# A change to a kernel

A Trainium2 kernel in raw Bass. Each change is traced through the code before it is run; then its result is given, and at the end why.

## The inputs

From the reference program:

~~~python
D_MODEL = 2048
BATCH = 1
SEQ = 256
DEPTH = 1
DEC_BATCH = 8
DEC_SEQ = 8
PAST_LEN = 2048
PAGE_SIZE = 128
RWKV_WIDTH = D_MODEL // 2
HEAD_DIM = 64
N_HEADS = RWKV_WIDTH // HEAD_DIM
POOL_WIDTH = D_MODEL // 2
POOL_WINDOWS = (2, 4, 8, 16)
N_POOL_GROUPS = len(POOL_WINDOWS)
POOL_GROUP = POOL_WIDTH // N_POOL_GROUPS
POOL_BUF = max(POOL_WINDOWS) - 1
PLE_DIM = 256
DECAY_RANK = max(32, int(round(1.8 * D_MODEL ** 0.5 / 32)) * 32)
AAA_RANK = max(32, int(round(1.8 * D_MODEL ** 0.5 / 32)) * 32)
MV_RANK = max(32, int(round(1.3 * D_MODEL ** 0.5 / 32)) * 32)
N_BRANCH = 2
IN_COLS = 4 * RWKV_WIDTH + 2 * POOL_WIDTH + N_BRANCH * D_MODEL
RMS_EPS = 1e-6
GN_EPS = 64e-5
DECAY_SCALE = 0.606531
kernel_name = "rwkv7_pool_gated_hybrid_step"
_drawn_inputs = setup_inputs
def setup_inputs(seed: int = 0) -> dict:
    key = jax.random.key(seed)
    ks = iter(jax.random.split(key, 48))
    nrm = lambda shape, s: jax.random.normal(next(ks), shape, jnp.float32) * s
    uni = lambda shape: jax.random.uniform(next(ks), shape, jnp.float32)
    L, R, P, D = DEPTH, RWKV_WIDTH, POOL_WIDTH, D_MODEL
    return {
        "x_prompt": nrm((BATCH, SEQ, D), 1.0),
        "x_sample": nrm((DEC_BATCH, DEC_SEQ, D), 1.0),
        "state_wkv": nrm((L, DEC_BATCH, N_HEADS, HEAD_DIM, HEAD_DIM), 0.3),
        "state_shift": nrm((L, DEC_BATCH, D), 1.0),
        "state_pool": nrm((L, DEC_BATCH, POOL_BUF, P), 1.0),
        "p_prompt": nrm((L, BATCH, SEQ, PLE_DIM), 1.0),
        "p_sample": nrm((L, DEC_BATCH, DEC_SEQ, PLE_DIM), 1.0),
        "norm_pre": 1.0 + nrm((L, D), 0.05),
        "norm_post": 1.0 + nrm((L, D), 0.05),
        "w_in": nrm((L, D, IN_COLS), D ** -0.5),
        "mu_rkv": uni((L, 3, R)),
        "mu_lora": uni((L, 3, D)),
        "w0": nrm((L, R), 1.0),
        "w1": nrm((L, D, DECAY_RANK), D ** -0.5),
        "w2": nrm((L, DECAY_RANK, R), 0.5 * DECAY_RANK ** -0.5),
        "a0": nrm((L, R), 0.1),
        "a1": nrm((L, D, AAA_RANK), D ** -0.5),
        "a2": nrm((L, AAA_RANK, R), 0.5 * AAA_RANK ** -0.5),
        "v0": nrm((L - 1, R), 0.1),
        "v1": nrm((L - 1, D, MV_RANK), D ** -0.5),
        "v2": nrm((L - 1, MV_RANK, R), 0.5 * MV_RANK ** -0.5),
        "k_k": 0.85 + nrm((L, R), 0.05),
        "k_a": 1.0 + nrm((L, R), 0.05),
        "r_k": nrm((L, R), 0.1),
        "ln_w": 1.0 + nrm((L, R), 0.05),
        "ln_b": nrm((L, R), 0.01),
        "pool_w": nrm((L, N_POOL_GROUPS, POOL_GROUP, POOL_GROUP), POOL_GROUP ** -0.5),
        "pool_scale": 1.0 + nrm((L, P), 0.05),
        "w_branch": nrm((L, N_BRANCH, R, D), R ** -0.5),
        "w_out": nrm((L, D, D), D ** -0.5),
        "w_ple": nrm((L, PLE_DIM, D), PLE_DIM ** -0.5),
        "w_ple_gate": nrm((L, D, D), D ** -0.5),
    }
def setup_inputs(seed=0):
    import zlib
    import numpy as np
    out = dict(_drawn_inputs(seed))
    spreads = {}
    factors = {'k_k': 19.081, 'ln_b': 21.841, 'pool_scale': 2.856, 'ln_w': 4.417}
    for name, (base, spread) in spreads.items():
        noise = np.random.default_rng([zlib.crc32(name.encode()), seed]).standard_normal(out[name].shape)
        drawn = base * np.exp(spread * noise) if base else spread * noise
        out[name] = __import__('jax').numpy.asarray(drawn.astype(out[name].dtype))
    for name, factor in factors.items():
        out[name] = (out[name] * factor).astype(out[name].dtype)
    return out
~~~

## The kernel

This version passes the check below. Parts that the changes do not touch are left out, as marked.

~~~python
from contextlib import ExitStack
import numpy as np
import concourse.bass as bass
from concourse import mybir
F32 = mybir.dt.float32
F32R = mybir.dt.float32r
BF16 = mybir.dt.bfloat16
ALU = mybir.AluOpType
ACT = mybir.ActivationFunctionType
ds = bass.ds
P = 128
D = 2048
# ... lines 13 to 15 left out
HD = 64
TP = 256
NB = 8
TB = 8
T = TP + NB * TB
TS = T + NB
C = 64
BLK = 32
G = T // C
# ... lines 25 to 52 left out
TILES_STEP = 6
ACC_STEP = 4 - TILES_STEP
# ... lines 55 to 119 left out
def build(nc, x_prompt, x_sample, state_wkv, state_shift, state_pool, p_prompt, p_sample, norm_pre, norm_post,
# ... lines 121 to 123 left out
    with ExitStack() as ctx:
# ... lines 125 to 158 left out
        vS = r1.take("vS", [P, T])
# ... lines 160 to 181 left out
        aBD = r1.take("aBD", [P, G, 2, C])
        bBD = r1.take("bBD", [P, G, 2, C])
        kBD = r1.take("kBD", [P, G, 2, C])
        vBD = r1.take("vBD", [P, G, 2, C])
        ABD = r1.take("ABD", [P, G, 2, C])
        AKBD = r1.take("AKBD", [P, G, 2, C])
        YBD = r1.take("YBD", [P, G, 2, C])
        BtBD = r1.take("BtBD", [P, GP, 2, C])
        KtBD = r1.take("KtBD", [P, GP, 2, C])
        VtBD = r1.take("VtBD", [P, G, 2, C])
        ZaBD = r1.take("ZaBD", [P, 2, C])
        EndBD = r1.take("EndBD", [P, 2, C])
        S0T = r1.take("S0T", [P, NB, P])
# ... lines 195 to 214 left out
        Vs = r1.take("Vs", [P, G, C])
# ... lines 216 to 222 left out
        tails = r1.take("tails", [P, 2, C])
        xpB = at(used["sq"][0], "xpB", [P, NB, C])
# ... lines 225 to 315 left out
        end = max(b for _, b in used.values())
        room = (nc.sbuf_usable_end if not callable(nc.sbuf_usable_end) else nc.sbuf_usable_end())
        assert base + 4 * end <= room, (base + 4 * end, room)
        assert used["S0n"][0] >= used["xw"][1] and used["S0n"][1] <= used["hT"][0]
        assert used["pt"][1] <= used["hl"][1] and used["la1"][1] <= used["gp"][1]
        acc = [ctx.enter_context(nc.psum_tensor(f"acc{i}", [P, 512], F32)) for i in range(2)]
        B01, B23, B45 = [ctx.enter_context(nc.psum_tensor(f"wide{i}", [P, 1024], F32)) for i in range(3)]
# ... lines 323 to 333 stand in the diff
            x1h_ready g3_ready yt_ps par_ready chain h_rows h_split kk_ps kk_rn rk_ready kkn_ready rh_ready rk_ps
            bv_ready score_ps ark_ready t_ps t_ready m_ps rhs_ps rhs_ready u_ps u_ready
            s_ps xpb_ready mean_ps mixed pyb_ps ybl_ready mb_ready ml_ready o2_ready x1l_ready g3m yo_ready raw0 raw1
            raw2 raw3 dve_step waits""".split():
            sems[name] = ctx.enter_context(nc.semaphore(name))
        s = sems
        def cfs(name):
            a, b = CF[name]
            return cf[:, a:b]
# ... lines 343 to 345 left out
        ident, istk, ones2, meand = [cfs(n) for n in ("ident", "istk", "ones2", "meand")]
        def half(q):
            return slice(HD * q, HD * q + HD)
        def grp(t):
            return t[:, :].rearrange("p (g c) -> p g c", g=G)
        def flat(t, g):
            return t[:, g].rearrange("p h c -> p (h c)")
        def tok(g):
            return slice(C * g, C * g + C)
# ... lines 355 to 362 left out
        def _(sp):
            def load(view, k0, col, count, j, free=True):
                slot = j % SLOTS
                if free:
# ... lines 367 to 370 left out
            def load_tiles(cols, count, free):
                for n, col in enumerate(cols):
                    for h in range(2):
                        j = 2 * n + h
                        load(w_in_v, KC * h, col, count, j, free=free or j >= SLOTS)
# ... lines 376 to 386 left out
            load_tiles((COL_K, COL_R, COL_V, COL_G), 0, free=False)
# ... lines 388 to 432 left out
        def _(pool):
            gp_ = nc.gpsimd
            def wait_alone(name, value):
                pool.wait_ge(s[name], value)
                pool.sem_inc(s["waits"], 1)
            gp_.memset(zsh[:, 0:1], 0.0).then_inc(s["filled"], 1)
            gp_.memset(stat[:, 2:4], 1.0).then_inc(s["filled"], 1)
            def pair_params(q):
                gp_.tensor_copy(cur_p[:, :], par[:, :].rearrange("p (n q) -> p n q", q=PAIRS)[:, :, ds(q, 1)]
                                .rearrange("p n q -> p (n q)")).then_inc(s["cur_p_ready"], 1)
            def main_params(r):
                gp_.tensor_copy(cur_m[:, :], par[:, :].rearrange("p (n q) -> p n q", q=PAIRS)[:, :, ds(r, 1)]
                                .rearrange("p n q -> p (n q)")).then_inc(s["cur_m_ready"], 1)
            def pair_loads(q):
                pool.dma_start(lw2[:, :], w2[0][:, ds(q * P, P)]).then_inc(s["lw2_in"], 16)
                pool.dma_start(la2[:, :], a2[0][:, ds(q * P, P)]).then_inc(s["lw2_in"], 16)
                for h in range(2):
                    head = state_wkv[0].rearrange("b h i j -> i b h j")[:, :, ds(q * 2 + h, 1), :].rearrange("i b h j -> i b (h j)")
                    for jb in range(2):
                        for ib in range(2):
                            pool.dma_start(S0n[HD * h + BLK * jb:HD * h + BLK * (jb + 1), :, BLK * ib:BLK * (ib + 1)],
                                           head[BLK * ib:BLK * (ib + 1), :, BLK * jb:BLK * (jb + 1)]).then_inc(s["s0_in"], 16)
# ... lines 455 to 458 left out
            pool.wait_ge(s["par_done"], 4)
# ... lines 460 to 465 left out
            pool.wait_ge(s["last_done"], 2)
            for n in range(2):
                src = hlastT[:, P * n:P * (n + 1)]
                pool.dma_start(shift_prompt[0, 0].rearrange("(k p) -> k p", p=P)[8 * n:8 * n + 8, :],
                               src[0:8, :]).then_inc(s["rows_out"], 16)
                for k in range(8):
                    pool.dma_start(shift_sample[0, :, P * (8 * n + k):P * (8 * n + k + 1)],
                                   src[8 + NB * k:8 + NB * (k + 1), :]).then_inc(s["rows_out"], 16)
# ... lines 474 to 490 stand in the diff
                wait_alone("cur_n_ready", r + 1)
                wait_alone("exp_ready", r * 3 + 2)
                pl = pd[:, TP:T].rearrange("p (b t) -> p b t", t=TB)[:, :, TB - 1:TB]
                gp_.tensor_tensor(zr[:, :, 2 * TB:2 * TB + C], istk.unsqueeze(1).to_broadcast([P, NB, C]),
                                  pl.to_broadcast([P, NB, C]), ALU.mult).then_inc(s["dpl_ready"], 1)
                wait_alone("dpl_ready", r + 1)
            def mix_sample(r):
# ... lines 498 to 500 left out
                for n, t in enumerate((bBD, kBD)):
                    gp_.tensor_tensor(tail4[:, n].rearrange("p h (b t) -> p h b t", t=TB),
                                      t[:, G - 1].rearrange("p h (b t) -> p h b t", t=TB),
                                      pl.unsqueeze(1).to_broadcast([P, 2, NB, TB]), ALU.mult).then_inc(s["tail_ready"], 1)
            def mix_out(r):
                wait_alone("tails_ready", r * 2 + 2)
                bm = cfs("batch").unsqueeze(2).to_broadcast([P, NB, C])
                gp_.tensor_tensor(xpK[:, :, :], tails[:, 1, :].unsqueeze(1).to_broadcast([P, NB, C]), bm,
                                  ALU.mult).then_inc(s["xpk_ready"], 1)
                wait_alone("end_ready", r + 1)
                for h in range(2):
                    pool.dma_start(wkv_prompt[0, 0][ds(r * 2 + h, 1)].rearrange("h i j -> (h i) j"),
                                   eo[half(h), half(h)]).then_inc(s["eout"], 16)
                wait_alone("send_ready", r + 1)
                for h in range(2):
                    pool.dma_start(wkv_sample[0].rearrange("b h i j -> i b h j")[:, :, ds(r * 2 + h, 1), :]
                                   .rearrange("i b h j -> i b (h j)"), so[half(h), :, :]).then_inc(s["sout"], 16)
                wait_alone("eout", r * 32 + 32)
                wait_alone("sout", r * 32 + 32)
            with pool.Fori(1, PAIRS) as q:
                r = q - 1
                wait_alone("acc_free", q * TILES_STEP + (ACC_STEP - 3))
                pair_params(q)
                wait_alone("cur_p_ready", q + 1)
# ... lines 525 to 527 left out
                wait_alone("s0t_ready", q * 2)
# ... lines 529 to 537 left out
            pool.wait_ge(s["acc_free"], ACC_ALL)
            pool.dma_start(spt[:, :], state_pool[0].rearrange("b t c -> (b t) c")).then_inc(s["pool_in"], 16)
            for t in ues[0:3]:
                gp_.memset(t[:, :, 0:BUF], 0.0).then_inc(s["filled"], 1)
            def halo_tokens(g):
                u = uS[:, 2 * g:2 * g + 2, :]
                gp_.tensor_copy(ues[g][:, :, BUF:BUF + TP], u[:, :, 0:TP]).then_inc(s["filled"], 1)
                gp_.tensor_copy(ues[g][:, :, BUF + TP:EXT].rearrange("p k (b t) -> p k b t", b=NB)[:, :, :, BUF:BUF + TB],
                                u[:, :, TP:T].rearrange("p k (b t) -> p k b t", b=NB)).then_inc(s["filled"], 1)
# ... lines 547 to 549 left out
            pool.dma_start(pool_sample[0, :, 0:BUF - TB, :], state_pool[0, :, TB:BUF, :]).then_inc(s["rows_out"], 16)
# ... lines 551 to 553 left out
            pool.dma_start(pool_prompt[0, 0], utok[0:BUF, :]).then_inc(s["rows_out"], 16)
            for b in range(NB):
                pool.dma_start(pool_sample[0, b, BUF - TB:BUF, :],
                               utok[BUF + TB * b:BUF + TB * (b + 1), :]).then_inc(s["rows_out"], 16)
            pool.wait_ge(s["rows_out"], 16 * (18 + 1 + 1 + NB))
# ... lines 559 to 570 left out
        def _(act):
            A = nc.scalar
            def split_hi(count, j, rounds):
# ... lines 574 to 577 left out
                A.copy(wh[:, slot, :], wraw[:, slot, :]).then_inc(s["hi_ready"], 1)
# ... lines 579 to 581 left out
            def evac_mixed(mu, bank, used_chunks, last):
                act.wait_ge(s["chunk_used"], used_chunks)
                act.wait_ge(s["acc_free"], last)
                act.wait_ge(s["cur_p_ready"], mu[1])
# ... lines 586 to 596 left out
            act.wait_ge(s["filled"], 2)
            A.activation(stat[:, 3:4], stat[:, 3:4], ACT.Sqrt).then_inc(s["x_stat"], 1)
            act.wait_ge(s["const_in"], 16)
            for t in range(3):
# ... lines 601 to 604 left out
                A.activation(stat[0:n, t:t + 1], stat[0:n, t:t + 1], ACT.Sqrt, scale=1.0 / D,
                             bias=cfs("eps")[0:n, 0:1]).then_inc(s["x_stat"], 1)
            for j in range(2):
                split_hi(0, j, 0)
            for c in range(4):
                act.wait_ge(s["hT_done"], 8 + 2 * (c + 1))
                A.copy(hh[:, 4 * c * TS:4 * (c + 1) * TS], hT[:, 4 * c * TS:4 * (c + 1) * TS]).then_inc(s["hh_done"], 1)
# ... lines 612 to 617 left out
            def key_squares(r, t, hi):
                act.wait_ge(s["cur_m_ready"], r + 1)
                A.activation(t, kS[:, :], ACT.Square, scale=cur_m[:, K_K:K_K + 1]).then_inc(s["ksq_ready"], 1)
                act.wait_ge(s["ksq_ready"], r * 2 + 1)
                A.copy(hi[:, :], t).then_inc(s["ksq_ready"], 1)
            def key_roots(r, t):
                act.wait_ge(s["kk_max"], r + 1)
                A.activation(t, t, ACT.Sqrt).then_inc(s["kk_norm"], 1)
            for j in range(CH_FIRST):
                if j + AHEAD >= SLOTS:
                    ahead(0, 0, j)
                if j == 4:
                    act.wait_ge(s["acc_free"], 1)
                    act.wait_ge(s["map_in"], 32)
                    A.copy(ones_r[:, :], ones2).then_inc(s["act_start"], 1)
                    key_squares(0, norm0, first_h)
                if j == 2:
                    act.wait_ge(s["dh_done"], 4)
                    act.wait_ge(s["last_ps"], 2)
                    A.copy(hlastT[:, 0:P], B[4][0:72, 0:P]).then_inc(s["last_done"], 1)
                    A.copy(hlastT[:, P:2 * P], B[5][0:72, 0:P]).then_inc(s["last_done"], 1)
                if j % 2 == 1 and j < 7:
                    n = j // 2
                    act.wait_ge(s["chunk_used"], 2 * n + 2)
                    if n:
                        act.wait_ge(s["acc_free"], n)
                    act.wait_ge(s["cur_p_ready"], 1)
                    act.wait_ge(s["filled"], 1)
# ... lines 646 to 652 left out
            act.wait_ge(s["xw_used"], 2 * KT)
            A.activation(t1[:, :], B[0][0:RANK, 0:T], ACT.Tanh).then_inc(s["act_start"], 1)
            A.copy(la[:, :], B[1][0:RANK, 0:T]).then_inc(s["act_start"], 1)
            def decays(r):
                act.wait_ge(s["lora2_ps"], r + 1)
                A.activation(pm[:, :], B[0][:, 0:T], ACT.Sigmoid, bias=cur_m[:, W0:W0 + 1]).then_inc(s["decay_in"], 1)
                A.activation(aS[:, :], B[1][:, 0:T], ACT.Sigmoid, bias=cur_m[:, A0:A0 + 1]).then_inc(s["a_ready"], 1)
            def gates(free):
                act.wait_ge(s["acc_free"], free)
                A.activation(sgt[:, :], gS[:, :], ACT.Sigmoid).then_inc(s["sg_ready"], 1)
            def mix(r, q):
# ... lines 664 to 667 left out
                go(0)
                act.wait_ge(s["cum_ready"], r + 1)
                act.wait_ge(s["acc_free"], r * TILES_STEP + (ACC_STEP + TILES_STEP))
                A.activation(pi[:, :], cl[:, :], ACT.Exp, scale=DECAY).then_inc(s["exp_ready"], 1)
                A.activation(pd[:, :], cl[:, :], ACT.Exp, scale=-DECAY).then_inc(s["exp_ready"], 1)
# ... lines 673 to 683 stand in the diff
                act.wait_ge(s["ah_ready"], r + 1)
                for h in range(2):
                    A.copy(aBD[half(h), :, h, :], ar[half(h), 0, :].rearrange("p (g c) -> p g c", g=G))
                act.wait_ge(s["bh_ready"], r + 1)
                for h in range(2):
                    A.copy(bBD[half(h), :, h, :], grp(bU)[half(h)]).then_inc(s["bbd_ready"], 1)
# ... lines 690 to 692 left out
                act.wait_ge(s["z_ps"], r + 1)
                zp = B45.rearrange("p (b n) -> p b n", b=NB)
                A.copy(Zs[:, 1, :].rearrange("p (b t) -> p b t", t=TB), zp[:, :, TB:2 * TB])
                A.copy(S0D[:, :, :], zp[:, :, 2 * TB:2 * TB + C]).then_inc(s["s0d_ready"], 1)
                for h in range(2):
                    A.copy(ZaBD[half(h), h, :].rearrange("p (b t) -> p b t", t=TB), zp[half(h), :, 0:TB]
                           ).then_inc(s["zabd_ready"], 1)
# ... lines 700 to 704 left out
                A.copy(BtBD[:, :, :, :].rearrange("p g h c -> p (g h c)"), B[4][:, :]).then_inc(s["keys_ready"], 1)
                A.copy(KtBD[:, :, :, :].rearrange("p g h c -> p (g h c)"), B[5][:, :]).then_inc(s["keys_ready"], 1)
# ... lines 707 to 709 left out
                for h in range(2):
                    A.copy(YBD[half(h), :, h, :], Y[half(h)]).then_inc(s["ybd_ready"], 1)
                act.wait_ge(s["tail_ps"], r + 1)
                for h in range(2):
                    A.copy(tails[half(h)], B[5][half(h), 0:4 * C].rearrange("p (n h c) -> p n h c", n=2, h=2)[:, :, h, :]
                           ).then_inc(s["tails_ready"], 1)
                more = not isinstance(q, int)
                if more:
                    key_squares(q, rn[:, :], keys_h)
                for g in range(GP):
# ... lines 720 to 724 left out
                    if g == 1 and more:
                        key_roots(q, rn[:, :])
                act.wait_ge(s["u_ready"], r * GP + GP)
                for h in range(2):
                    A.copy(UBD[half(h), :, h, :], Us[half(h)]).then_inc(s["ubd_ready"], 1)
                act.wait_ge(s["s_ready"], r * GP + GP)
                for h in range(2):
                    A.copy(SBD[half(h), 0:GP - 1, h, :], Ss[half(h), 0:GP - 1, :]).then_inc(s["sbd_ready"], 1)
                for h in range(2):
                    A.copy(EndBD[half(h), h, :], Ss[half(h), GP - 1, :]).then_inc(s["endbd_ready"], 1)
                go(10)
                act.wait_ge(s["o_ps"], r + 1)
                A.copy(O_h[:, :], B[4][:, 0:T]).then_inc(s["o_ready"], 1)
                act.wait_ge(s["end_ps"], r + 1)
                A.copy(eo[:, :], B[0][:, 0:P]).then_inc(s["end_ready"], 1)
# ... lines 740 to 742 left out
                A.copy(dsq_h[:, :], dsq[:, :]).then_inc(s["dsq_ready"], 1)
                go(11)
                act.wait_ge(s["var_ps"], r + 1)
                A.activation(sd[:, :], B[2][:, 0:T], ACT.Sqrt, scale=1.0 / HD, bias=cfs("eps")[:, 1:2]).then_inc(s["sd_done"], 1)
# ... lines 747 to 759 left out
            def high_y(m):
                act.wait_ge(s["yb_ready"], m + 1)
                A.copy(ybh[:, m * T:(m + 1) * T], ytmp[:, m % 2, :]).then_inc(s["yb_done"], 1)
            early(0)
            act.wait_ge(s["y_done"], PAIRS)
            A.copy(yah[:, :], yf[:, :]).then_inc(s["yah_ready"], 1)
            act.wait_ge(s["acc_free"], ACC_ALL)
# ... lines 767 to 771 left out
            for j in range(2, 10):
# ... lines 773 to 777 left out
                if j == 3:
                    act.wait_ge(s["utok_ps"], 4)
                    for n in range(2):
                        A.copy(utok[:, 512 * n:512 * (n + 1)], B[4 + n][0:NB * TB + BUF, :]).then_inc(s["utok_ev"], 1)
# ... lines 782 to 788 left out
            for i in range(EARLY):
# ... lines 790 to 792 left out
                A.copy(mh[:, T * i:T * (i + 1)], mm_[:, i % 2, :]).then_inc(s["mh_ready"], 1)
# ... lines 794 to 888 left out
        def _(dve):
# ... lines 890 to 897 left out
            def tile_out(q, n):
# ... lines 899 to 909 left out
                    V.tensor_copy((kS, rS, vS, gS)[n][:, :], bank).then_inc(s["acc_free"], 1)
                else:
# ... lines 912 to 914 left out
                        V.tensor_copy(t[:, where], bank).then_inc(s["acc_free"], 1)
                    else:
                        dve.wait_ge(s["gsig_ready"], q)
                        V.tensor_tensor(t[:, where], bank, gsig, ALU.mult).then_inc(s["acc_free"], 1)
            def row_parameters():
                dve.wait_ge(s["par_ready"], 2)
                V.tensor_copy(par[:, 0:NROW * PAIRS], B[4][:, 0:NROW * PAIRS]).then_inc(s["par_done"], 1)
                dve.wait_ge(s["par_done"], 2)
                V.tensor_scalar(par[:, OM_R * PAIRS:(OM_V + 1) * PAIRS], par[:, 0:3 * PAIRS], -1.0, 1.0,
                                ALU.mult, ALU.add).then_inc(s["par_done"], 1)
                V.tensor_scalar(par[:, OM_KA * PAIRS:(OM_KA + 1) * PAIRS], par[:, K_A * PAIRS:(K_A + 1) * PAIRS], -1.0, 1.0,
                                ALU.mult, ALU.add).then_inc(s["par_done"], 1)
# ... lines 927 to 952 left out
            V.tensor_copy(par2[:, :], B[5][:, 0:NPAR2]).then_inc(s["par_done"], 1)
            dve.wait_ge(s["par_done"], 1)
# ... lines 955 to 978 left out
            def key_low(r, t, hi, lo):
                dve.wait_ge(s["ksq_ready"], r * 2 + 2)
                V.tensor_tensor(lo[:, :], t, hi[:, :].bitcast(F32), ALU.subtract).then_inc(s["ksq_lo"], 1)
            def key_floor(r, bank, t):
                dve.wait_ge(s["kk_ps"], r + 1)
                V.tensor_scalar(t, bank[:, 0:T], 1e-24, None, ALU.max).then_inc(s["kk_max"], 1)
            def key_inverse(r, t):
                dve.wait_ge(s["kk_norm"], r + 1)
# ... lines 987 to 998 left out
            for j in range(2, CH_FIRST):
                if j != 4:
                    ahead(0, j)
                for k in MAP_TILES[j]:
                    for m, mu in enumerate((MUW, MUA)):
                        n = 2 * k + m
                        if n >= 4:
                            dve.wait_ge(s["xw_used"], n - 3)
                        V.scalar_tensor_tensor(xw[:, n % 4, :], dhv[:, k, :], par2[:, mu + k:mu + k + 1], hTv[:, k, 0:T],
                                               ALU.mult, ALU.add).then_inc(s["xw_ready"], 1)
# ... lines 1009 to 1014 left out
                if j == 6:
                    key_floor(0, B[2], norm0)
                    dve.wait_ge(s["map_in"], 32)
                    V.scalar_tensor_tensor(dev_r[:, :], ones2, -1.0 / HD, ident, ALU.mult, ALU.add).then_inc(s["act_start"], 1)
            key_inverse(0, norm0)
            dve.wait_ge(s["map_in"], 32)
            V.tensor_copy(terms[:, :, 1, :], cfs("unit").unsqueeze(1).to_broadcast([P, G, 4])).then_inc(s["base_step"], 1)
# ... lines 1022 to 1024 left out
                return [OCT * (i // OCT) + k for i in range(32)]
            def hex_row(k):
                return [HEX * (i // HEX) + k for i in range(32)]
            def states_turned(r, hs=range(2)):
                for h in hs:
# ... lines 1030 to 1035 stand in the diff
                dve.wait_ge(s["cum_ready"], r + 1)
                V.tensor_tensor(pm[:, :], cl[:, :], pm[:, :], ALU.subtract).then_inc(s["cumx_ready"], 1)
            def mix(r, q):
                more = not isinstance(q, int)
                def go(j):
# ... lines 1041 to 1043 left out
                dve.wait_ge(s["cur_m_ready"], r + 1)
# ... lines 1045 to 1048 left out
                dve.wait_ge(s["acc_free"], r * TILES_STEP + (ACC_STEP + TILES_STEP))
# ... lines 1050 to 1064 left out
                V.scalar_tensor_tensor(ar[:, 0, :], kkn[:, :], -1.0, pm[:, :], ALU.mult, ALU.mult).then_inc(s["ah_ready"], 1)
                V.tensor_tensor(ar[:, 1, :], rS[:, :], pd[:, :], ALU.mult).then_inc(s["rh_ready"], 1)
                dve.wait_ge(s["ah_ready"], r + 1)
# ... lines 1068 to 1072 left out
                V.tensor_tensor(bU[:, :], kkn[:, :], aS[:, :], ALU.mult).then_inc(s["bh_ready"], 1)
                dve.wait_ge(s["rk_ps"], r + 1)
                V.tensor_tensor(bv[:, :], B[3][:, 0:T], vS[:, :], ALU.mult).then_inc(s["bv_ready"], 1)
# ... lines 1076 to 1092 left out
                V.tensor_scalar(cross16[:, :, :], inner[:, :, OCT:HEX], cfs("upper8"), None, ALU.mult).then_inc(s["base_step"], 1)
# ... lines 1094 to 1098 left out
                V.tensor_scalar(cross[:, :, :], oct_in[:, :, 4:8], cfs("upper"), None, ALU.mult).then_inc(s["base_step"], 1)
# ... lines 1100 to 1113 left out
                V.tensor_scalar(octo[:, :, 0:4], quad[:, :, :], cfs("upper"), None, ALU.mult).then_inc(s["base_step"], 1)
                for k in range(4):
                    V.stream_shuffle(rows4[:, :, k, :], quad[:, :, :], oct_row(4 + k)).then_inc(s["base_step"], 1)
                V.tensor_scalar(parts[:, :, 4, :], quad[:, :, :], cfs("lowers"), None, ALU.mult).then_inc(s["base_step"], 1)
# ... lines 1118 to 1124 left out
                for h in range(2):
                    V.transpose(ABD[half(h), 0:GP, h, :], Am[half(h), 0:GP, :]).then_inc(s["ark_ready"], 1)
# ... lines 1127 to 1142 left out
                V.tensor_scalar(sixteen[:, :, 0:OCT], octo[:, :, :], cfs("upper8"), None, ALU.mult).then_inc(s["base_step"], 1)
                V.tensor_scalar(parts8[:, :, OCT, :], octo[:, :, :], cfs("lower8"), None, ALU.mult).then_inc(s["base_step"], 1)
# ... lines 1145 to 1156 left out
                V.tensor_tensor(parts8[:, :, 0:OCT, :], sixteen[:, :, 0:OCT].unsqueeze(3).to_broadcast([P, G, OCT, OCT]),
# ... lines 1158 to 1162 left out
                V.tensor_tensor(Y[:, :, :].rearrange("p g (o e) -> p g o e", e=HEX),
                                sixteen[:, :, :].unsqueeze(2).to_broadcast([P, G, C // HEX, HEX]),
                                cfs("octs").unsqueeze(1).unsqueeze(3).to_broadcast([P, G, C // HEX, HEX]), ALU.mult
                                ).then_inc(s["y_ready"], 1)
                lv = CM["level"][0]
                def turned(n):
                    dve.wait_ge(s["y_ready"], r * (LEVELS + 1) + n + 1)
                    for h in range(2):
                        V.transpose(XBD[half(h), 0:GP, h, :], Y[half(h), 0:GP, :]).then_inc(s["x_ready"], 1)
                for n in range(LEVELS):
# ... lines 1173 to 1177 left out
                    else:
                        V.tensor_tensor(AKBD[:, :, :, :], sk[:, :, 0, :].unsqueeze(2).to_broadcast(bd),
# ... lines 1180 to 1185 left out
                    if n == 0:
                        out(2)
                        for h in range(2):
                            V.transpose(ABD[HD * h + BLK:HD * (h + 1), 0:GP, h, 0:BLK],
                                        Am[HD * h:HD * h + BLK, 0:GP, BLK:C]).then_inc(s["ark_ready"], 1)
# ... lines 1191 to 1194 left out
                for g in range(GP):
# ... lines 1196 to 1198 left out
                    if g == 1 and more:
                        key_floor(q, B[1], rn[:, :])
                    dve.wait_ge(s["u_ps"], r * GP + g + 1)
                    if g == 0:
                        V.tensor_copy(Us[:, 0:G:G - 1, :], B[3][:, 0:2 * C].rearrange("p (a c) -> p a c", a=2)).then_inc(s["u_ready"], 1)
                        if more:
# ... lines 1205 to 1210 stand in the diff
                        V.tensor_scalar(Ss[:, 0, :], B[0][:, 0:C], decay, None, ALU.mult).then_inc(s["s_ready"], 1)
                    else:
                        dve.wait_ge(s["sd_ready"], r * (GP - 1) + g)
                        V.scalar_tensor_tensor(Ss[:, g, :], B[0][:, 0:C], decay, Sd[:, :], ALU.mult, ALU.add).then_inc(s["s_ready"], 1)
                    if g in (1, 3):
# ... lines 1216 to 1224 stand in the diff
                V.tensor_tensor(O_l[:, :], B[4][:, 0:T], O_h[:, :].bitcast(F32), ALU.subtract).then_inc(s["sum_lo"], 1)
                if more:
                    key_inverse(q, rn[:, :])
                dve.wait_ge(s["dsq_ready"], r * 2 + 2)
                V.tensor_tensor(dsq_l[:, :], dsq[:, :], dsq_h[:, :].bitcast(F32), ALU.subtract).then_inc(s["sum_lo"], 1)
                dve.wait_ge(s["send_ps"], r + 1)
                dve.wait_ge(s["s0d_ready"], r + 1)
                V.tensor_tensor(so[:, :, :].rearrange("p b c -> p (b c)"), B[3][:, :],
                                S0D[:, :, :].rearrange("p b c -> p (b c)"), ALU.add).then_inc(s["send_ready"], 1)
                if more:
                    states_turned(q, (0,))
                go(11)
                if more:
# ... lines 1238 to 1240 left out
                if more:
                    decays(q)
                dve.wait_ge(s["cur_n_ready"], r + 1)
                dve.wait_ge(s["dve_step"], r * 3 + 1)
                V.scalar_tensor_tensor(dO[:, :], B[5][:, 0:T], cur_n[:, 0:1], sd[:, :], ALU.mult, ALU.mult).then_inc(s["dve_step"], 1)
                dve.wait_ge(s["dve_step"], r * 3 + 2)
                V.scalar_tensor_tensor(dO[:, :], dO[:, :], cur_n[:, 1:2], bv[:, :], ALU.add, ALU.add).then_inc(s["dve_step"], 1)
                dve.wait_ge(s["dve_step"], r * 3 + 3)
# ... lines 1249 to 1256 stand in the diff
            mix(PAIRS - 1, PAIRS)
            def early(*js):
                for j in js:
                    ahead(BASE_EARLY, j)
            E = EXT
            count = cfs("count").rearrange("p (g t) -> p g t", t=16)
            steps = 3
            def window(g, pause=None, between=None):
                nonlocal steps
# ... lines 1266 to 1272 stand in the diff
                src = ues[g]
                for n in range(g + 1):
                    if n == pause:
                        between(0)
# ... lines 1277 to 1285 left out
                V.tensor_tensor(head[:, :, :], src[:, :, BUF:BUF + 16],
                                count[:, g].unsqueeze(1).to_broadcast([P, 2, 16]), ALU.mult).then_inc(s["chain"], 1)
# ... lines 1288 to 1329 left out
            dve.wait_ge(s["rows_out"], 16 * (18 + 1 + 1 + NB))
# ... lines 1331 to 1365 left out
            def out_tile(n, m, first=False):
# ... lines 1367 to 1370 left out
                V.tensor_tensor(o2[:, ds(n * (2 * T) + m * T, T)], acc[m][:, 0:T],
                                par2[:, ds(n * 2 + (NPOST + m), 1)].to_broadcast([P, T]), ALU.mult).then_inc(s["o2_ready"], 1)
# ... lines 1373 to 1431 left out
        def _(pe):
# ... lines 1433 to 1449 left out
            def transpose(out, in_):
                rows = in_.shape[0]
                return M.transpose(out, in_, ident[0:rows, 0:rows])
# ... lines 1453 to 1474 left out
            class Stream:
                def __init__(self, q):
                    self.q, self.at = q, 0
                def advance(self, n):
                    q = self.q
                    first = isinstance(q, int) and q == 0
                    for _ in range(n):
                        tile, kt = self.at // KT, self.at % KT
                        if kt == 0 and not (first and tile < 2):
                            pe.wait_ge(s["acc_free"], tile - 1 if first else q * TILES_STEP + (ACC_STEP + tile - 1))
                        width = TS if tile < 3 and not (isinstance(q, int) and q == PAIRS) else T
                        chunk(0 if first else q * CH_STEP + BASE_STEP, 2 * tile + kt // KC, acc[tile % 2], hh, hl, TS,
                              width, KC * (kt // KC), kt // KC == 0, kt // KC == 1, part=[kt % KC])
                        self.at += 1
            def key_sum(r, bank, hi, lo):
                pe.wait_ge(s["ksq_lo"], r + 1)
# ... lines 1491 to 1493 left out
            for c in range(4):
                pe.wait_ge(s["h_split"], c + 1)
                if c:
                    first.advance(4)
                    continue
                pe.wait_ge(s["hi_ready"], 1)
                for k in range(4):
                    w, a = slice(P * k, P * (k + 1)), slice(TS * k, TS * (k + 1))
# ... lines 1502 to 1504 left out
                for k in range(4):
                    w, a = slice(P * k, P * (k + 1)), slice(TS * k, TS * (k + 1))
                    M.matmul(acc[0][:, 0:TS], wl[:, 0, w], hh[:, a], start=False, stop=False)
                first.at = 4
            for j in range(1, CH_FIRST):
                if j > 1:
                    first.advance(KC if j < CH_FIRST - 1 else KC // 2)
                if j == 2:
                    pe.wait_ge(s["par_done"], 4)
# ... lines 1514 to 1517 left out
                for n in [2 * k + m for k in MAP_TILES[j] for m in range(2)]:
                    k = n // 2
                    pe.wait_ge(s["xw_ready"], n + 1)
                    M.matmul(B[n % 2][0:RANK, 0:T], (lw1, la1)[n % 2][:, k, :], xw[:, n % 4, :],
                             start=k == 0, stop=k == KT - 1).then_inc(s["xw_used"], 1)
                if j == 5:
# ... lines 1524 to 1530 stand in the diff
                pe.wait_ge(s["last_done"], 2)
                pe.wait_ge(s["lw2_in"], r * 32 + 32)
                pe.wait_ge(s["act_start"], 2)
# ... lines 1534 to 1544 stand in the diff
                pe.wait_ge(s["vs_ready"], r * 2 + 2)
                pe.wait_ge(s["rh_ready"], r * 2 + 2)
                pe.wait_ge(s["dpl_ready"], r + 1)
                pe.wait_ge(s["s0t_ready"], r * 2 + 2)
                for b in range(NB):
                    last = M.matmul(B45[:, P * b:P * b + 2 * TB + C], S0T[:, b, :], zr[:, b, :], start=True, stop=True)
                last.then_inc(s["z_ps"], 1)
                pe.wait_ge(s["bbd_ready"], r * 2 + 2)
                pe.wait_ge(s["kbd_ready"], r * 2 + 2)
                for g in range(G):
                    last = M.matmul(B01[:, P * g:P * (g + 1)].rearrange("p (a c) -> p a c", a=2), flat(bBD, g),
# ... lines 1556 to 1558 left out
                for g in range(G):
                    last = M.matmul(B23[:, P * g:P * (g + 1)].rearrange("p (a c) -> p a c", a=2), flat(kBD, g),
                                    ar[:, :, tok(g)], start=True, stop=True)
                last.then_inc(s["score_ps"], 1)
                st.advance(AFTER["scores"])
                def products(n):
                    pe.wait_ge(s["y_ready"], r * (LEVELS + 1) + n + 1)
                    for g in range(GP):
                        last = M.matmul(B[0][:, tok(g)], flat(ABD, g), Y[:, g, :], start=True, stop=True)
                    last.then_inc(s["t_ps"], 1)
                def update(n):
                    pe.wait_ge(s["t_ready"], r * LEVELS + n + 1)
                    pe.wait_ge(s["x_ready"], r * (2 * LEVELS) + 2 * n + 2)
                    for g in range(GP):
                        last = M.matmul(B[1][:, tok(g)], flat(XBD, g), Tm[:, g, :], start=True, stop=True)
                    last.then_inc(s["m_ps"], 1)
                def turned_keys():
                    pe.wait_ge(s["zabd_ready"], r * 2 + 2)
                    for t, bank in ((bBD, B[4]), (kBD, B[5])):
                        for g in range(GP):
                            last = transpose(bank[:, P * g:P * (g + 1)], flat(t, g))
                    last.then_inc(s["bt_ps"], 1)
                for n in range(LEVELS):
                    pe.wait_ge(s["ark_ready"], r * 5 + (3 if n == 0 else 5))
                    products(n)
                    st.advance(AFTER["product"])
# ... lines 1585 to 1587 left out
                    st.advance(AFTER["update"])
# ... lines 1589 to 1594 left out
                for g in range(GP):
                    M.matmul(B[2][:, 0:C], flat(AKBD, g), Vs[:, g, :], start=True, stop=g == 0)
                    if g == 0:
                        M.matmul(B[2][:, C:2 * C], flat(AKBD, G - 1), Vs[:, G - 1, :], start=True, stop=False)
                        last = M.matmul(B[2][:, C:2 * C], ZaBD[:, :, :].rearrange("p h c -> p (h c)"), istk, start=False, stop=True)
# ... lines 1600 to 1614 left out
                    M.matmul(B[0][:, 0:C], flat(BtBD, g), Us[:, g, :], start=False, stop=True).then_inc(s["s_ps"], 1)
# ... lines 1616 to 1632 left out
                transpose(B[0][:, 0:P], EndBD[:, :, :].rearrange("p h c -> p (h c)")).then_inc(s["end_ps"], 1)
# ... lines 1634 to 1821 left out
~~~

## The check

Each version is built for the chip and then run in the instruction-level simulator with its race detector on. The run must end, and the outputs must be finite and agree with the reference within bounds. A version can fail by a data race, a semaphore race, a deadlock, NaN or inf, wrong values, a read of memory that it has not written, or a refusal by the build. The simulator fills memory that was never written with NaN and refuses most reads of bytes that still belong to an earlier tile.

## Change 1, to the kernel above

~~~diff
--- before.py
+++ after.py
@@ -323,11 +323,11 @@
         B = [w[:, 512 * i:512 * (i + 1)] for w in (B01, B23, B45) for i in range(2)]
         sems = {}
         for name in """y_out0 y_out1 root_table lo_ready x_in0 x_in1 x_in2 eout sout const_in rows_in rows2_in lora_in map_in filled
-            last_done rows_out cur_p_ready lw2_in s0_in s0d_ready par_done xw_ready xw_used cur_m_ready cur_n_ready acc_free vbd_ready
+            last_done rows_out cur_p_ready lw2_in s0_in s0d_ready par_done xw_ready xw_used cur_m_ready cur_n_ready acc_free v_turned
             a_ready kf_ready sg_ready sgs_ready exp_ready api_ready kbd_ready bbd_ready tail_ready dpl_ready
             tails_ready xpk_ready end_ready send_ready lora2_ps yal_ready pool_in utok_ev chunk_used x2_in
             xT_ready x1a x1b ytk_ready ple_ps hi_ready zsh_ready hT_ps x_stat hT_done hh_done dh_done last_ps act_start
-            s0t_ready ksq_ready ksq_lo decay_in kk_max kk_norm cum_ready cumx_ready ah_ready bh_ready z_ps zabd_ready vt_ps
+            s0t_ready ksq_ready ksq_lo decay_in kk_max kk_norm cum_ready cumx_ready ah_ready bh_ready z_ps zabd_ready
             vs_ready bt_ps akb_ready keys_ready y_ready ybd_ready x_ready base_step tail_ps s_ready sd_ready endbd_ready
             sbd_ready ubd_ready end_ps o_ps o_ready send_ps sum_lo dsq_ready var_ps sd_done y_done yah_ready
             gsig_ready yb_ready gates_ready yb_done utok_ps sb_ready m_ready mh_ready so_ready xT_ps pT_ps emb_done sacc_ready ssq_ps srt
@@ -474,17 +474,13 @@
             pool.wait_ge(s["rows_out"], 16 * 18)
             pool.wait_ge(s["xw_ready"], 2 * KT)
             pool.wait_ge(s["xw_used"], 2 * KT)
-            blocks = (vBD, aBD, bBD, kBD, YBD, ABD, ZaBD, EndBD, S0T)
+            blocks = (vBD, aBD, bBD, kBD, YBD, ABD, VtBD, ZaBD, EndBD, S0T)
             for t in blocks:
                 gp_.memset(t[:], 0.0).then_inc(s["filled"], 1)
             pool.wait_ge(s["filled"], 2 + len(blocks))
             pool.wait_ge(s["map_in"], 32)
             def mix(r):
                 wait_alone("cur_m_ready", r + 1)
-                wait_alone("acc_free", r * TILES_STEP + 3)
-                for h in range(2):
-                    gp_.tensor_copy(vBD[half(h), :, h, :], grp(vS)[half(h)]).then_inc(s["vbd_ready"], 1)
-                wait_alone("vbd_ready", r * 2 + 2)
                 wait_alone("acc_free", r * TILES_STEP + (ACC_STEP + TILES_STEP))
                 gp_.tensor_copy(cur_n[:, :], par[:, LN_W * PAIRS:(LN_B + 1) * PAIRS].rearrange("p (n q) -> p n q", q=PAIRS)
                                 [:, :, ds(r, 1)].rearrange("p n q -> p (n q)")).then_inc(s["cur_n_ready"], 1)
@@ -673,11 +669,9 @@
                 act.wait_ge(s["cumx_ready"], r + 1)
                 A.activation(pm[:, :], pm[:, :], ACT.Exp, scale=-DECAY).then_inc(s["exp_ready"], 1)
                 go(1)
-                act.wait_ge(s["vt_ps"], r + 1)
-                A.copy(VtBD[:, :, :, :].rearrange("p g h c -> p (g h c)"), B45[:, 0:2 * T])
-                for h in range(2):
-                    A.copy(Vs[half(h)], B45[half(h), 0:2 * T].rearrange("p (g h c) -> p g h c", g=G, h=2)[:, :, h, :]
-                           ).then_inc(s["vs_ready"], 1)
+                act.wait_ge(s["v_turned"], r * 5 + 5)
+                for h in range(2):
+                    A.copy(VtBD[half(h), :, h, :], Vs[half(h)]).then_inc(s["vs_ready"], 1)
                 act.wait_ge(s["kf_ready"], r * 3 + 3)
                 for h in range(2):
                     A.copy(kBD[half(h), :, h, :], grp(kf)[half(h)]).then_inc(s["kbd_ready"], 1)
@@ -1030,6 +1024,14 @@
                     if h == 0:
                         dve.wait_ge(s["s0_in"], r * 128 + 128)
                     V.transpose(S0T[half(h), :, half(h)], S0n[half(h), :, :]).then_inc(s["s0t_ready"], 1)
+            def values_turned(r, free):
+                dve.wait_ge(s["acc_free"], free)
+                V.transpose(Vs[:, :, :], grp(vS)).then_inc(s["v_turned"], 1)
+                dve.wait_ge(s["v_turned"], r * 5 + 1)
+                for h in range(2):
+                    low, high = slice(HD * h, HD * h + BLK), slice(HD * h + BLK, HD * h + HD)
+                    V.transpose(Vs[high, :, 0:BLK], grp(vS)[low, :, BLK:C]).then_inc(s["v_turned"], 1)
+                    V.transpose(Vs[low, :, BLK:C], grp(vS)[high, :, 0:BLK]).then_inc(s["v_turned"], 1)
             def decays(r):
                 dve.wait_ge(s["decay_in"], r + 1)
                 V.tensor_tensor_scan(cl[:, :], cfs("segment"), pm[:, :], 0.0, ALU.mult, ALU.add).then_inc(s["cum_ready"], 1)
@@ -1205,6 +1207,10 @@
                             key_low(q, rn[:, :], keys_h, keys_l)
                     else:
                         V.tensor_copy(Us[:, g, :], B[3][:, 0:C]).then_inc(s["u_ready"], 1)
+                    if g == 2:
+                        dve.wait_ge(s["tails_ready"], r * 2 + 2)
+                        V.tensor_tensor(xpB[:, :, :], tails[:, 0, :].unsqueeze(1).to_broadcast([P, NB, C]),
+                                        cfs("batch").unsqueeze(2).to_broadcast([P, NB, C]), ALU.mult).then_inc(s["xpb_ready"], 1)
                     dve.wait_ge(s["s_ps"], r * GP + g + 1)
                     decay = pd[:, C * g + C - 1:C * g + C]
                     if g == 0:
@@ -1216,9 +1222,8 @@
                         go(8 + g // 2)
                     if g == 0:
                         out(3)
-                dve.wait_ge(s["tails_ready"], r * 2 + 2)
-                V.tensor_tensor(xpB[:, :, :], tails[:, 0, :].unsqueeze(1).to_broadcast([P, NB, C]),
-                                cfs("batch").unsqueeze(2).to_broadcast([P, NB, C]), ALU.mult).then_inc(s["xpb_ready"], 1)
+                if more:
+                    values_turned(q, q * TILES_STEP + (ACC_STEP + 3))
                 go(10)
                 out(4)
                 dve.wait_ge(s["o_ready"], r + 1)
@@ -1249,8 +1254,9 @@
                 dve.wait_ge(s["sgs_ready"], r + 1)
                 V.tensor_tensor(yf[:, ds(r * T, T)], dO[:, :], sg[:, :], ALU.mult).then_inc(s["y_done"], 1)
                 out(5)
-            dve.wait_ge(s["filled"], 2 + 9)
+            dve.wait_ge(s["filled"], 2 + 10)
             states_turned(0)
+            values_turned(0, 3)
             decays(0)
             with dve.Fori(1, PAIRS) as q:
                 mix(q - 1, q)
@@ -1266,7 +1272,7 @@
                 w = WINDOWS[g]
                 u = uS[:, 2 * g:2 * g + 2, :]
                 samples = ues[g][:, :, BUF + TP:E].rearrange("p k (b t) -> p k b t", b=NB)
-                dve.wait_ge(s["filled"], 14 + 2 * g + 2)
+                dve.wait_ge(s["filled"], 15 + 2 * g + 2)
                 a = NB * BUF * (2 * g % 4)
                 V.tensor_copy(samples[:, :, :, 0:BUF], B[g // 2][:, a:a + 2 * NB * BUF]
                               .rearrange("p (k b t) -> p k b t", k=2, b=NB)).then_inc(s["chain"], 1)
@@ -1524,7 +1530,7 @@
                     pe.wait_ge(s["act_start"], 1)
                     key_sum(0, B[2], first_h, first_l)
             first.advance(KC // 2)
-            AFTER = dict(maps=17, values=3, bonus=8, scores=31, product=3,
+            AFTER = dict(maps=20, bonus=8, scores=31, product=3,
                          update=2, chain_rhs=2, chain_u=2, chain_state=1, mean=5, chain_end=3)
             def mix(r, q):
                 st = Stream(q)
@@ -1534,11 +1540,6 @@
                 M.matmul(B[0][:, 0:T], lw2[:, :], t1[:, :], start=True, stop=True)
                 M.matmul(B[1][:, 0:T], la2[:, :], la[:, :], start=True, stop=True).then_inc(s["lora2_ps"], 1)
                 st.advance(AFTER["maps"])
-                pe.wait_ge(s["vbd_ready"], r * 2 + 2)
-                for g in range(G):
-                    last = transpose(B45[:, P * g:P * (g + 1)], flat(vBD, g))
-                last.then_inc(s["vt_ps"], 1)
-                st.advance(AFTER["values"])
                 pe.wait_ge(s["rk_ready"], r + 1)
                 M.matmul(B[3][:, 0:T], ones2, sq[:, :], start=True, stop=True).then_inc(s["rk_ps"], 1)
                 st.advance(AFTER["bonus"])
~~~

### Trace

1. Hunks in order.
 - Semaphore list: `vbd_ready` becomes `v_turned`; `vt_ps` is dropped.
 - Pool: VtBD joins the memset blocks (9 to 10). In Pool's `mix`, the copies into vBD and their two waits go.
 - ACT: the evacuation of B45 into VtBD and Vs becomes two copies Vs to VtBD, `vs_ready` still +2.
 - DVE: new `values_turned`, five transposes vS to Vs, `v_turned` +5.
 - DVE: the xpB product moves from after the g loop to g == 2.
 - DVE: `values_turned(q, ...)` follows the loop; `values_turned(0, 3)` precedes the Fori; `filled` waits are raised by one.
 - PE: the vBD transposes into B45 go; `maps=17, values=3` becomes `maps=20`.

2. Names. `vbd_ready` and `vt_ps` lose both producers and waits in the printed code. vBD is still zeroed but has no other printed use. Any use in an omitted line cannot be seen.

3. `filled` counts. Two early memsets plus ten blocks give 12, which matches `2 + 10`. Three ues memsets give 15, and each `halo_tokens` adds 2. For g=0 the wait is 17, for g=3 it is 23; the total is 2+10+3+8 = 23. The three raised constants agree, and each wait still lands on its own group.

4. Is the transposed layout right? Wanted: Vs[(h, token), g, channel] = vS[(h, channel), g, token]. The Trainium skill's VectorE page says the transpose works on independent 32x32 blocks. `V.transpose(Vs[:, :, :], grp(vS))` therefore makes Vs[32p+i, g, 32f+j] = vS[32p+j, g, 32f+i], which is right only where the block inside a head equals the free block. For h=0, low is 0:32 and high 32:64. Rows 32:64 (tokens 32:64), columns 0:32 (channels 0:32) need vS[0:32, g, 32:64] transposed: the line `Vs[high, :, 0:BLK]` from `grp(vS)[low, :, BLK:C]` does that. Rows 0:32, columns 32:64 need vS[32:64, g, 0:32]; the next line does that. For h=1 the same holds with 64:96 and 96:128. All four wrong blocks are overwritten. The same cross-quadrant form appears in `V.transpose(ABD[HD * h + BLK:HD * (h + 1), ...`, with one SBUF input, so the two-input quadrant hazard does not arise.

5. Is the overwrite ordered after the full transpose? Pair 0: the full transpose brings `v_turned` to 1, the wait is 0*5+1, and the four patches reach 5. Pair 4: the base is 20, the wait 21, the end 25. Pair 7: the base is 35, the wait 36, the end 40. Only DVE increments it. ACT waits r*5+5, so it sees all five. The patches touch disjoint blocks. vS and Vs both come from `r1.take`, and the matrices are 4-byte; no dtype change shows.

6. Does `acc_free` name the V tile? First pass: K, R, V, G give 1 to 4, so V is 3, as passed. For q, the step opens at 6q-2 and `width = TS if tile < 3` puts K, R, V first, so V ends at 6q+1 = q*6 + (-2+3). At q=1 that is 7, at q=7 it is 43. Can DVE hang on itself? `out(2)` is issued at n == 0 of LEVELS and `out(3)` at g == 0, both ahead of the call, so the count is already 6q+2. For pair 0 the first-pass tiles must all be out before the Fori, because mix(0) waits for 4 on the same queue and a Fori body shared by all q cannot hold them; only `decays` lies between the call and the Fori. The exact line is omitted.

7. Does writing Vs for q, late in mix(r), destroy values of pair r still in use? Printed reads of Vs are the PE rhs products with AKBD and ACT's copies to VtBD. Line `M.matmul(B[0][:, 0:C], flat(BtBD, g), Us[:, g, :], start=False, ...)` has an omitted opening product, presumably KtBD with Vs, in the same group. DVE waits `s_ps` r*GP+g+1 for g = 0 to 3 before the call. The TensorE page states that matmuls complete in program order, so the earlier ones are finished. ACT's reads finished before `vs_ready` r*2+2, which PE awaited ahead of the z products. Could the output products after the loop read Vs? They produce channel rows and need block-diagonal values as stationary operand, the form of VtBD; those lines are omitted.

8. VtBD for pair r is no longer held back by a PE transpose. Can ACT overwrite it while PE still reads it for r-1? Before the new copies ACT waits `cumx_ready` r+1 and `cum_ready` r+1. DVE issues `decays(q)` in mix(r-1) after `dve.wait_ge(s["send_ps"], r + 1)`, where that r is the previous pair. ACT itself had waited `o_ps`. Both consumers of VtBD are thus finished. Closed through `cum_ready`.

9. Zeros in VtBD. It used to be written whole; now only its diagonal blocks are. DVE waits `filled` 12 before `values_turned(0, 3)`, and ACT waits `v_turned` 5, so the memset precedes the copies. The off-diagonal blocks stay zero provided nothing overlays VtBD. The printed declaration is a plain `take`; lines 195 to 315 are partly omitted, so an overlay cannot be excluded there.

10. vS reuse. DVE reads vS in `values_turned(r)`, in `bv` and overwrites it at `out(2)` in mix(r), in that order on one queue, with many waits between. Pool's read is gone. If ACT writes mixed values into vS, it first passes `v_turned` r*5+5, so it follows the transposes' reads.

11. xpB at g == 2. It lies on sq (512 floats per partition). PE's read of sq finished by `rk_ps`, awaited before `bv`. Is `tails_ready` reachable there? ACT issues the tails copies before its own g loop, and DVE has already passed `u_ps` for g=2, which depends on that loop. No cycle. What follows sq in memory is omitted; the write was already in this pair, only two chain steps later.

12. Removed waits on PE and B45. The z products now write B45 first. They wait `rh_ready` from DVE's mix(r), later than DVE's read of `B[5]` for dO in r-1, and ACT's O_h read precedes `o_ready`, which DVE awaited. B[3] for `rk_ps`: `advance(20)` opens tile 1, waiting q*6-2 = 6r+4, the last tile out, issued after DVE's read of `B[3]`.

13. Stream. 17+3 = 20, so the total is unchanged. Positions 17 to 19 are tile 1, kt 1 to 3, in the chunk that position 16 already opened. No new weight wait is moved before `rk_ready`.

14. Pool without the vBD work still waits `acc_free` 6r+4 before cur_n. That tile is `out(5)`, after DVE's dO read of cur_n in r-1.

15. Weighing. No certain fault was found. The riskiest access is the early write of Vs for the next pair at the end of mix(r); it closes on `dve.wait_ge(s["s_ps"], r * GP + g + 1)` at g=3. What remains is hidden: an overlay of VtBD or Vs in omitted declarations, or a late reader of Vs, which would give wrong values or a race. The forecast is a pass.

Verdict before the run: it passes the check (chance of passing: 82 in 100).

### Result

The version passed the check. It also gave the right result on a Trainium2 chip.

## Why change 1 passed

A near version deadlocked:

~~~text
DeadlockException: Deadlock detected!
simulate(): machine quiescent with 42 timeline(s) still parked — deadlock:
  core 0 I-1308: parked on SemWait { wait: SyncWait { sync_type: semaphore, id: 238, ant_name: Some("mean_ps"), wait_mode: sem_ge_reg, wait_value: None, wait_reg: Some("Activation_Activation___fori_1113_i_snap_1116") }, receive_overhead_ns: 8 }
  core 0 I-2524: parked on SemWait { wait: SyncWait { sync_type: semaphore, id: 126, ant_name: Some("acc_free"), wait_mode: sem_ge_reg, wait_value: None, wait_reg: Some("DVE_tmp_2521") }, receive_overhead_ns: 7 }
[cut]
~~~

From that version to this one:

~~~diff
--- before.py
+++ after.py
@@ -1025,6 +1025,6 @@
                         dve.wait_ge(s["s0_in"], r * 128 + 128)
                     V.transpose(S0T[half(h), :, half(h)], S0n[half(h), :, :]).then_inc(s["s0t_ready"], 1)
-            def values_turned(r):
-                dve.wait_ge(s["acc_free"], r * TILES_STEP + 3)
+            def values_turned(r, free):
+                dve.wait_ge(s["acc_free"], free)
                 V.transpose(Vs[:, :, :], grp(vS)).then_inc(s["v_turned"], 1)
                 dve.wait_ge(s["v_turned"], r * 5 + 1)
@@ -1224,5 +1224,5 @@
                         out(3)
                 if more:
-                    values_turned(q)
+                    values_turned(q, q * TILES_STEP + (ACC_STEP + 3))
                 go(10)
                 out(4)
@@ -1257,5 +1257,5 @@
             dve.wait_ge(s["filled"], 2 + 10)
             states_turned(0)
-            values_turned(0)
+            values_turned(0, 3)
             decays(0)
             with dve.Fori(1, PAIRS) as q:
~~~

The easiest place to break is the wait inside `values_turned`, now near the end of DVE's pair body. DVE itself raises `acc_free`, one per evacuated tile, so a wait there may ask only for tiles that DVE has already issued.

`ACC_STEP` is -2. Step q opens at 6q-2, 4 for q=1. The call stands after `out(3)` and before `out(4)`, so 6q+2 = 8 is reachable. `values_turned(q, q * TILES_STEP + (ACC_STEP + 3))` asks 6q+1 = 7, exactly when the third tile, V, is out.

The near version asked `r * TILES_STEP + 3` with r = q: 9 at q=1. The ninth increment comes from `out(4)`, queued behind the wait on the same engine. The message fits: I-2524 is parked on `acc_free` with register `DVE_tmp_2521`. I-1308, with an Activation register, waits for `mean_ps`, likely downstream, since DVE's later `sum_lo` work never issues.

The code decides this: an engine cannot wait for an increment that its own later instruction makes. For pair 0 both forms give 3. At the call, the printed PE reads of Vs for pair r are over, because DVE has passed `s_ps` for every g.

The trace in hindsight. The forecast was right. Step 6 decided it: V ends at 6q+1 and 6q+2 is already out, so DVE does not hang on itself; 7 against 8 at q=1 and 43 against 44 at q=7 recount correctly. Step 3 is false in "The three raised constants agree": two literals are raised, 9 to 10 and 14 to 15; Pool's wait follows `len(blocks)`. Its sums 12, 15, 17 and 23 hold.

Step 7 guessed "presumably KtBD with Vs" and the output products' operand; steps 6 (pair 0's evacuations), 8 (readers of VtBD) and 9 and 11 (overlays) rested on left-out lines. The pass shows that none of these doubts makes this version fail the check, and the chip run gave the right result.

To carry over. When a wait moves into an engine's own queue and that engine raises the semaphore, count the increments issued before the wait, for the first loop trip and the last. Recompute the target with the loop's own base, since a formula that fits pair 0 may ask for a later increment in the loop.
